# A change to a kernel

A Trainium2 kernel in raw Bass. Each change is traced through the code before it is run; then its result is given, and at the end why.

## The inputs

From the reference program:

~~~python
D_MODEL = 2048
BATCH = 1
SEQ = 256
DEPTH = 1
CHUNK = 64
M_HEADS = 4
M_QK_DIM = 128
M_V_DIM = 256
M_CONV = 4
A_HEADS = 8
A_HEAD_DIM = 128
A_PAST_CHUNKS = 8
A_MAX_REL = 128
D_FF = 5632
FFN_CONV = 3
EPS = 1e-6
NEG = -1e30
M_QK = M_HEADS * M_QK_DIM
M_V = M_HEADS * M_V_DIM
A_W = A_HEADS * A_HEAD_DIM
SPLITS = (M_QK, M_QK, M_V, M_V, M_HEADS, M_HEADS, A_W, A_W, A_W, D_MODEL, D_MODEL)
PROJ_WIDTH = sum(SPLITS)
kernel_name = "hybrid_mlstm_chunkattn_convffn"
_drawn_inputs = setup_inputs
def setup_inputs(seed: int = 0) -> dict:
    key = jax.random.key(seed)
    ks = jax.random.split(key, 24)
    f32 = jnp.float32
    def nrm(k, shape, scale):
        return jax.random.normal(k, shape, f32) * scale
    return {
        "x": nrm(ks[0], (BATCH, SEQ, D_MODEL), 1.0),
        "norm_mix": 1.0 + nrm(ks[1], (DEPTH, D_MODEL), 0.02),
        "w_in": nrm(ks[2], (DEPTH, D_MODEL, PROJ_WIDTH), D_MODEL ** -0.5),
        "conv_qk_w": nrm(ks[3], (DEPTH, M_CONV, 2 * M_QK), M_CONV ** -0.5),
        "conv_qk_b": nrm(ks[4], (DEPTH, 2 * M_QK), 0.02),
        "b_igate": nrm(ks[5], (DEPTH, M_HEADS), 0.1),
        "b_fgate": jnp.linspace(3.0, 6.0, M_HEADS, dtype=f32)[None, :] + nrm(ks[6], (DEPTH, M_HEADS), 0.1),
        "m_norm": 1.0 + nrm(ks[7], (DEPTH, M_V), 0.02),
        "rel_bias": nrm(ks[8], (DEPTH, A_HEADS, 2 * A_MAX_REL + 1), 0.5),
        "gate_bias": nrm(ks[9], (DEPTH, 2, D_MODEL), 0.02),
        "w_branch_m": nrm(ks[10], (DEPTH, M_V, D_MODEL), M_V ** -0.5),
        "w_branch_a": nrm(ks[11], (DEPTH, A_W, D_MODEL), A_W ** -0.5),
        "w_out": nrm(ks[12], (DEPTH, D_MODEL, D_MODEL), D_MODEL ** -0.5),
        "norm_ffn": 1.0 + nrm(ks[13], (DEPTH, D_MODEL), 0.02),
        "w_up": nrm(ks[14], (DEPTH, D_MODEL, 2 * D_FF), D_MODEL ** -0.5),
        "conv_ffn_w": nrm(ks[15], (DEPTH, FFN_CONV, D_FF), FFN_CONV ** -0.5),
        "conv_ffn_b": nrm(ks[16], (DEPTH, D_FF), 0.02),
        "w_down": nrm(ks[17], (DEPTH, D_FF, D_MODEL), D_FF ** -0.5),
        "norm_final": 1.0 + nrm(ks[18], (D_MODEL,), 0.02),
    }
def setup_inputs(seed=0):
    import zlib
    import numpy as np
    out = dict(_drawn_inputs(seed))
    spreads = {}
    factors = {'norm_mix': 4.713,
     'conv_qk_b': 64.0,
     'b_igate': 200.0,
     'm_norm': 22.757,
     'gate_bias': 8.0,
     'norm_ffn': 10.454,
     'conv_ffn_b': 15.061,
     'norm_final': 22.861}
    for name, (base, spread) in spreads.items():
        noise = np.random.default_rng([zlib.crc32(name.encode()), seed]).standard_normal(out[name].shape)
        drawn = base * np.exp(spread * noise) if base else spread * noise
        out[name] = __import__('jax').numpy.asarray(drawn.astype(out[name].dtype))
    for name, factor in factors.items():
        out[name] = (out[name] * factor).astype(out[name].dtype)
    return out
~~~

## The kernel

This version passes the check below. Parts that the changes do not touch are left out, as marked.

~~~python
from contextlib import ExitStack
import concourse.bass as bass
from concourse import mybir
F32 = mybir.dt.float32
F32R = mybir.dt.float32r
ALU = mybir.AluOpType
ACT = mybir.ActivationFunctionType
AX_X = mybir.AxisListType.X
P = 128
CHUNK = 64
EPS = 1e-6
BIG = 1e30
COLS = 256
TILE_K = 8
AHEAD = 2
HALF_K = TILE_K // 2
RAW_SLOTS = 4
HALF_SLOTS = 2 * AHEAD
WARM_UP = 26
class OwnSteps:
    def __init__(self, eng, sem):
        self.eng, self.sem, self.base, self.count = eng, sem, 0, 0
    def add(self, ins):
        ins.then_inc(self.sem, 1)
        self.count += 1
    def settle(self):
        self.eng.wait_ge(self.sem, self.base + self.count)
    def enter(self, i, per):
        self.loop_base, self.per = self.base + self.count, per
        self.base, self.count = self.loop_base + i * per, 0
    def leave(self, times):
        assert self.count == self.per, (self.count, self.per)
        self.base, self.count = self.loop_base + times * self.per, 0
def hybrid_block(nc, x, norm_mix, w_in, conv_qk_w, conv_qk_b, b_igate, b_fgate, m_norm, rel_bias, gate_bias,
                 w_branch_m, w_branch_a, w_out, norm_ffn, w_up, conv_ffn_w, conv_ffn_b, w_down, norm_final, out):
    _, S, D = x.shape
    D_FF = w_down.shape[1]
    M_H = b_igate.shape[1]
    M_V = m_norm.shape[1]
    M_QK = conv_qk_w.shape[2] // 2
    DK, DV = M_QK // M_H, M_V // M_H
    A_H = rel_bias.shape[1]
    A_W = w_branch_a.shape[1]
    DH = A_W // A_H
    REL = rel_bias.shape[2]
    A_MAX_REL = REL // 2
    TT = S // P
    KD, KV, KF = D // P, M_V // P, D_FF // P
# ... lines 49 to 51 left out
    at = 0
# ... lines 53 to 57 left out
    DOWN_TILES = [TILE_K] * (KF // TILE_K) + [KF % TILE_K]
    NDT = len(DOWN_TILES)
    M_IT, A_IT, G_IT, B_IT, O_IT, U_IT, D_IT = 2, A_H // 2, 2, 4, 4, D_FF // COLS, 4
# ... lines 61 to 66 left out
    LAST_TILE, LAST_GROUP = t, g
    A_GATES = 3 * A_IT
    def place(name, i):
        t0, g0, tiles, groups = seg[name]
        return t0 + i * tiles, g0 + i * groups
    tpad = nc.dram_tensor("tpad_scratch", (A_H, 3 * P), F32, kind="Internal")
    x2_dram = nc.dram_tensor("x2_scratch", (P, KD * S), F32, kind="Internal").ap()
    with ExitStack() as ctx:
        def sb(name, shape, dt=F32):
            return ctx.enter_context(nc.sbuf_tensor(name, shape, dt))
        def sem(name):
            return ctx.enter_context(nc.semaphore(name))
        def region(kib, *sets):
            made = []
            for one in sets:
                with ExitStack() as s:
                    made += [s.enter_context(nc.sbuf_tensor(n, shape, dt)) for n, shape, dt in one]
            ctx.enter_context(nc.sbuf_tensor(f"hold_{made[0].name}", [P, kib * 256], F32))
            return made
# ... lines 86 to 89 left out
        stages = region(
# ... lines 91 to 103 left out
            [("hm_values", [P, KV, 2 * S], F32), ("mo_sum", [P, 2, 2, S], F32), ("conv_in", [P, 2, S + 4], F32),
             ("hold_f", [P, hm_size - 4 * S - 2 * (S + 4)], F32),
             ("mv", [P, TT, 2 * DV], F32), ("conv_out", [P, 2, S], F32), ("mq", [P, 2, S], F32), ("mk", [P, 2, S], F32),
             ("decay", [P, 2, 3 * P], F32), ("mprobs", [P, 2, 3 * P], F32), ("inv", [P, 2, S], F32),
             ("hval", [P, 2, 2, S], F32), ("hsq", [P, 2, 2, S], F32), ("pick", [M_H, M_H, P], F32),
             ("g_row", [M_H, S], F32), ("m_row", [M_H, S], F32), ("future", [P, P], F32)],
            [("hold_g", [P, 2 * hm_size + TT * 2 * DV + 6 * S], F32), ("wif_parts", [P, KD, 2, P], F32R)],
            [("act_parts", [P, KF, 2 * S], F32R), ("u_conv_in", [P, 2, S + 2], F32), ("u_conv_out", [P, 2, S], F32),
             ("u_silu", [P, 2, S], F32)])
        named = {r.name: r for r in stages}
        hm_parts, ha_parts, gates, merged_parts = (named[n] for n in ("hm_parts", "ha_parts", "gates", "merged_parts"))
        hm_values = named["hm_values"]
        x_rows, wif_raw, wif_parts, x_again, x_stage = (named[n] for n in ("x_rows", "wif_raw", "wif_parts", "x_again", "x_stage"))
# ... lines 117 to 119 left out
        scores, probs_t, mo_sum, conv_in, mv = (named[n] for n in ("scores", "probs_t", "mo_sum", "conv_in", "mv"))
        conv_out, mq, mk, decay, mprobs = (named[n] for n in ("conv_out", "mq", "mk", "decay", "mprobs"))
        inv, hval, hsq, pick, g_row, m_row = (named[n] for n in ("inv", "hval", "hsq", "pick", "g_row", "m_row"))
        future = named["future"]
        act_parts, u_conv_in, u_conv_out, u_silu = (named[n] for n in ("act_parts", "u_conv_in", "u_conv_out", "u_silu"))
        ident = sb("ident", [P, P])
        ones = sb("ones", [P, S])
        lows = sb("lows", [P, 2, 2, S])
        sums = sb("sums", [P, 2, 2, S])
# ... lines 129 to 134 left out
        main = ctx.enter_context(nc.psum_tensor("main", [P, 2, 2, 512], F32))
        aux = ctx.enter_context(nc.psum_tensor("aux", [P, 4, 512], F32))
        def row_bank(f):
            return aux[:, f, :] if f < 4 else main[:, f // 2 - 2, f % 2, :]
# ... lines 139 to 145 left out
        hi_ready, lo_ready, half_used, low_copied, group_summed = (
            sem(n) for n in ("hi_ready", "lo_ready", "half_used", "low_copied", "group_summed"))
        pool_const, wif_hi, wif_lo, vec_t, vec_ready, rel_pad = (
            sem(n) for n in ("pool_const", "wif_hi", "wif_lo", "vec_t", "vec_ready", "rel_pad"))
# ... lines 150 to 154 left out
        first_tap, conv_done, mqk_ready, mqk_done, decay_ready, mprob_ready, mnum_done, floor_ready = (
            sem(n) for n in ("first_tap", "conv_done", "mqk_ready", "mqk_done", "decay_ready", "mprob_ready",
                            "mnum_done", "floor_ready"))
        h_ready, hsq_ready, mss_done, mrms_ready, mo_ready, hm_ready, hm_hi, hm_lo, eps_ready, inv_ready = (
            sem(n) for n in ("h_ready", "hsq_ready", "mss_done", "mrms_ready", "mo_ready", "hm_ready", "hm_hi", "hm_lo",
                            "eps_ready", "inv_ready"))
        a_scored, a_max, a_exp, a_prob, a_turned, a_copied, a_out, ha_hi, ha_lo, gate_done = (
            sem(n) for n in ("a_scored", "a_max", "a_exp", "a_prob", "a_turned", "a_copied", "a_out", "ha_hi", "ha_lo",
                            "gate_done"))
        merged_ready, merged_hi, merged_lo, xs_copied, x2_sq, h2_hi, h2_lo, acc_ready, ss_done, rms_ready, r_ready = (
            sem(n) for n in ("merged_ready", "merged_hi", "merged_lo", "xs_copied", "x2_sq", "h2_hi", "h2_lo",
                            "acc_ready", "ss_done", "rms_ready", "r_ready"))
        u_scaled, u_tap, u_conv, u_act, u_silu_done, act_hi, act_lo = (
            sem(n) for n in ("u_scaled", "u_tap", "u_conv", "u_act", "u_silu_done", "act_hi", "act_lo"))
        x3_ready, x3_sq, x3_final, fin_ss, fin_rms, fin_r, rows_turned, rows_a, rows_v = (
            sem(n) for n in ("x3_ready", "x3_sq", "x3_final", "fin_ss", "fin_rms", "fin_r", "rows_turned", "rows_a",
                            "rows_v"))
        act_own, dve_own, pool_own = sem("act_own"), sem("dve_own"), sem("pool_own")
        V_MIX, V_FFN, V_FIN, V_CW, V_CB, V_MN, V_GB = 0, 16, 32, 48, 80, 88, 96
        V_UW, V_UB = P, P + 3 * KF
        def vcol(c):
            return vec[:, bass.ds(c, 1)]
        def turn_bank(k):
            return (main[:, 1, k % 6, :] if k % 6 < 2 else aux[:, k % 6 - 2, :])[:, 0:S]
        diag = r_bc[:].rearrange("p (t q) -> p t q", t=TT)
        block = ctx.enter_context(nc.Block())
        def tile_rows(j_in_seg, name):
            return DOWN_TILES[j_in_seg % NDT] if name == "D" else TILE_K
        @block.sync
        def _(sp):
            xr = x[0].rearrange("(t p) d -> p t d", p=P)
            sp.dma_start(vec_rows[V_MIX:V_MIX + KD, 0, :], norm_mix[0].rearrange("(r p) -> r p", p=P)).then_inc(mix_in, 16)
            for k in range(2 * TT):
                tt, half = k % 2, slice(k // 2 * (D // 2), (k // 2 + 1) * (D // 2))
                sp.dma_start(x_rows[:, tt, half], xr[:, tt, half]).then_inc(x_in[k], 16)
            def load(n, j, w, k0, kn, col):
                if not (isinstance(n, int) and n < RAW_SLOTS):
                    sp.wait_ge(lo_ready, 2 * (n - RAW_SLOTS + 1))
                src = w[0, k0 * P:(k0 + kn) * P, bass.ds(col, COLS)].rearrange("(k p) c -> p k c", p=P)
                sp.dma_start(raw[:, j % RAW_SLOTS, 0:kn, :], src).then_inc(w_loaded[j % RAW_SLOTS], 16)
            def load_group(n, j, w, col, count=2):
                for k in range(count):
                    load(n + k, j + k, w, k * TILE_K, TILE_K, col)
            def load_vectors():
                for r0, ap in ((V_FFN, norm_ffn[0].rearrange("(r p) -> r p", p=P)),
                               (V_FIN, norm_final.rearrange("(r p) -> r p", p=P)),
                               (V_CW, conv_qk_w[0].rearrange("k (r p) -> (k r) p", p=P)),
                               (V_CB, conv_qk_b[0].rearrange("(r p) -> r p", p=P)), (V_MN, m_norm[0].rearrange("(r p) -> r p", p=P)),
                               (V_GB, gate_bias[0].rearrange("k (r p) -> (k r) p", p=P))):
                    sp.dma_start(vec_rows[r0:r0 + ap.shape[0], 0, :], ap).then_inc(vec_in, 16)
                cw = conv_ffn_w[0].rearrange("k (r p) -> (k r) p", p=P)
                sp.dma_start(vec_rows[0:2 * KF, 1, :], cw[0:2 * KF, :]).then_inc(vec_in, 16)
                sp.dma_start(vec_rows[0:KF, 2, :], cw[2 * KF:3 * KF, :]).then_inc(vec_in, 16)
                sp.dma_start(vec_rows[KF:2 * KF, 2, :], conv_ffn_b[0].rearrange("(r p) -> r p", p=P)).then_inc(vec_in, 16)
# ... lines 209 to 245 left out
            for f in range(8):
                tt, q = f % 2, f // 2
                sp.wait_ge(rows_a if f % 2 == 0 else rows_v, f // 2 + 1)
                sp.dma_start(outr[:, tt, q * 512:(q + 1) * 512], rows_out[:, tt, q * 512:(q + 1) * 512]).then_inc(rows_stored, 16)
            sp.wait_ge(rows_stored, 8 * 16)
        @block.gpsimd
        def _(pool):
# ... lines 253 to 255 left out
            nc.gpsimd.affine_select(out=ident[:], in_=ident[:], compare_op=ALU.not_equal, fill=1.0, base=0,
                                    pattern=[[-1, P]], channel_multiplier=1).then_inc(pool_const, 1)
            own.add(nc.gpsimd.memset(wif_raw[:], 0.0))
            own.settle()
            wi = w_in[0].rearrange("(k p) c -> p k c", p=P)
            with nc.allow_non_contiguous_dma(reason="four columns of each gate"):
                pool.dma_start(wif_raw[:, :, 0:M_H], wi[:, :, offset["mi"]:offset["mi"] + M_H]).then_inc(wif_in, 16)
                pool.dma_start(wif_raw[:, :, 32:32 + M_H], wi[:, :, offset["mf"]:offset["mf"] + M_H]).then_inc(wif_in, 16)
                pool.dma_start(if_bias[0:M_H, 0:1], b_igate.rearrange("a h -> h a")).then_inc(wif_in, 16)
                pool.dma_start(if_bias[32:32 + M_H, 0:1], b_fgate.rearrange("a h -> h a")).then_inc(wif_in, 16)
            pool.dma_start(rel_rows[:, 0:REL], rel_bias[0]).then_inc(rel_in, 16)
            for buf, value in ((future, 0.0), (pick, 0.0), (ones, 1.0)):
                own.add(nc.gpsimd.memset(buf[:], value))
            own.settle()
            nc.gpsimd.affine_select(out=future[:], in_=future[:], compare_op=ALU.is_ge, fill=BIG, base=0,
                                    pattern=[[1, P]], channel_multiplier=-1).then_inc(pool_const, 1)
            nc.gpsimd.affine_select(out=pick[:], in_=pick[:], compare_op=ALU.not_equal, fill=1.0, base=0,
                                    pattern=[[-1, M_H], [0, P]], channel_multiplier=1).then_inc(pool_const, 1)
            pool.wait_ge(rel_pad, 1)
            pool.dma_start(tpad.ap(), rel_rows[:]).then_inc(tpad_out, 16)
            pool.wait_ge(tpad_out, 16)
            pool.wait_ge(x_turned, KD)
            pool.wait_ge(wif_lo, 1)
            for b in range(2):
                src = bass.AP(tensor=tpad, offset=1 + P * b, ap=[[1, P], [3 * P, A_H], [1, P]])
                pool.dma_start(hankel[:, :, b, :], src).then_inc(hankel_in, 16)
            pool.wait_ge(hankel_in, 32)
            for part, b in ((0, 0), (1, 1), (2, 0)):
                own.add(nc.gpsimd.tensor_copy(bias_qk[:, :, part * P:(part + 1) * P], hankel[:, :, b, ::-1]))
            own.settle()
            for part in (0, 2):
                nc.gpsimd.memset(bias_qk[0:CHUNK, :, part * P + CHUNK:(part + 1) * P], -BIG).then_inc(bias_ready, 1)
            for i in range(M_IT):
                for h in range(2):
                    pool.wait_ge(inv_ready, i + 1)
                    own.add(nc.gpsimd.tensor_tensor(hval[:, h], hval[:, h], inv[:, h:h + 1, :].to_broadcast([P, 2, S]), ALU.mult))
                    own.settle()
                    pool.wait_ge(mo_ready, 2 * i + h + 1)
                    nc.gpsimd.tensor_tensor(hm_values[:, 4 * i + 2 * h:4 * i + 2 * h + 2, 0:S], hval[:, h],
                                            mo_sum[:, h], ALU.mult).then_inc(hm_ready, 1)
            for half in range(2):
                pool.wait_ge(merged_ready, (half + 1) * B_IT)
                for tt in range(TT):
                    pool.dma_start(x_again[:, half * B_IT:(half + 1) * B_IT, tt, :],
                                   x[0, tt * P:(tt + 1) * P, half * (D // 2):(half + 1) * (D // 2)].rearrange(
                                       "p (m c) -> p m c", c=COLS)).then_inc(x_again_in[half], 16)
            with pool.Fori(0, O_IT) as i:
                _, g = place("O", i)
                for c in range(2):
                    pool.wait_ge(group_summed, g + c + 1)
                    pool.dma_start(x2_dram[:, bass.ds((2 * i + c) * 2 * S, 2 * S)],
                                   sums[:, c].rearrange("p a s -> p (a s)")).then_inc(x2_stored[c], 16)
            for c in range(2):
                pool.wait_ge(x2_stored[c], O_IT * 16)
            pool.wait_ge(half_used, 2 * seg["D"][0])
            pool.dma_start(x3[:].rearrange("p k s -> p (k s)"), x2_dram).then_inc(x3_in, 16)
        @block.scalar
        def _(act):
            own = OwnSteps(act, act_own)
            A = nc.scalar.activation
            def ahead(name, i, j):
                t0, _, tiles, _ = seg[name]
                slot, kh = (j + AHEAD) % RAW_SLOTS, tile_rows(j + AHEAD, name) // 2
                act.wait_ge(w_loaded[slot], 16 * ((t0 + j + AHEAD) // RAW_SLOTS + 1) + i * (16 * tiles // RAW_SLOTS))
                for f in range(2):
                    act.wait_ge(half_used, 2 * (t0 + j) + f + 1 + i * (2 * tiles))
                    A(parts[:, (2 * j + f) % HALF_SLOTS, 0:kh, 0, :], raw[:, slot, f * kh:(f + 1) * kh, :],
                      ACT.Copy).then_inc(hi_ready, 1)
            def copy_low(name, i, c, last_j, scale=1.0):
                t0, g0, tiles, groups = seg[name]
                act.wait_ge(half_used, 2 * (t0 + last_j + 1) + i * (2 * tiles))
                A(lows[:, c % 2], main[:, c % 2, :, S:2 * S], ACT.Copy, scale=scale).then_inc(low_copied, 1)
            def summed(name, i, c):
                _, g0, _, groups = seg[name]
                act.wait_ge(group_summed, g0 + c + 1 + i * groups)
# ... lines 331 to 354 left out
            def gates_low():
                act.wait_ge(if_done, 1)
                A(if_low_sb[:], aux[0:64, 0, S:2 * S], ACT.Copy).then_inc(if_low, 1)
            def gates_log():
                act.wait_ge(z_ready, 1)
                own.add(A(abs_row[:], z_row[:], ACT.Abs))
                own.settle()
                own.add(A(log_row[:], abs_row[:], ACT.Exp, scale=-1.0))
                own.settle()
                A(log_row[:], log_row[:], ACT.Ln, bias=1.0).then_inc(log_term, 1)
            def turn_c():
                act.wait_ge(c_turned, 1)
                A(ccol, aux[:, 1, 0:TT * M_H], ACT.Copy).then_inc(c_ready, 1)
            for i in range(M_IT):
                def first_taps(which):
                    summed("M", i, which)
                    for c in range(2):
                        ch = M_H * which + 2 * i + c
                        A(conv_out[:, c, :], conv_in[:, c, 4:4 + S], ACT.Identity, scale=vcol(V_CW + 3 * 8 + ch),
                          bias=vcol(V_CB + ch)).then_inc(first_tap, 1)
                def conv_silu(which):
                    act.wait_ge(conv_done, 2 * i + which + 1)
                    A((mq, mk)[which][:], conv_out[:], ACT.Silu).then_inc(mqk_ready, 1)
                def decays():
                    for h in range(2):
                        act.wait_ge(mqk_done, 2 * i + h + 1)
                        hd = 2 * i + h
                        own.add(A(decay[:, h, 0:S], aux[:, 2 + h, 0:S], ACT.Exp, bias=ccol[:, hd:hd + 1], scale=-1.0))
                        A(decay[:, h, S:S + P], aux[:, 2 + h, S:S + P], ACT.Exp, bias=ccol[:, M_H + hd:M_H + hd + 1],
                          scale=-1.0).then_inc(decay_ready, 1)
# ... lines 385 to 433 left out
            def gate(name, i, c, index):
                summed(name, i, c)
                for k in range(2):
                    A(gates[:, bass.ds(2 * index + k, 1), :], sums[:, 0, k:k + 1, :], ACT.Sigmoid,
                      bias=vcol(2 * index + k + V_GB)).then_inc(gate_done, 1)
# ... lines 439 to 467 left out
            with act.Fori(0, G_IT) as i:
                for c in range(2):
                    ahead("G", i, 2 * c)
                    for k in range(2):
                        both, values = (buf[:, bass.ds(4 * i + 2 * c + k, 1), :] for buf in (hm_parts, hm_values))
                        A(both[:, :, S:2 * S], values[:, :, 0:S], ACT.Copy,
                          scale=vcol(4 * i + 2 * c + k + V_MN)).then_inc(hm_hi, 1)
                    ahead("G", i, 2 * c + 1)
                    copy_low("G", i, c, 2 * c + 1)
                    gate("G", i, c, 2 * i + c + A_GATES)
            act.wait_ge(ha_lo, A_IT)
            with act.Fori(0, B_IT) as i:
                for c in range(2):
# ... lines 481 to 484 left out
                    act.wait_ge(merged_ready, 2 * i + c + 1)
                    A(merged_parts[:, bass.ds(4 * i + 2 * c, 2), 0:S], sums[:, 0], ACT.Copy).then_inc(merged_hi, 1)
            act.wait_ge(x_again_in[0], TT * 16)
            with act.Fori(0, O_IT) as i:
                for c in range(2):
                    A(x_stage[:].rearrange("p t (o c) -> p o t c", o=1), x_again[:, bass.ds(2 * i + c, 1), :, :], ACT.Copy).then_inc(xs_copied, 1)
                    ahead("O", i, 2 * c)
                    ahead("O", i, 2 * c + 1)
                    copy_low("O", i, c, 2 * c + 1)
                    summed("O", i, c)
                    for k in range(2):
                        A(h_parts[:, bass.ds(4 * i + 2 * c + k, 1), 0:S], sums[:, c, k:k + 1, :], ACT.Copy,
                          scale=vcol(4 * i + 2 * c + k + V_FFN)).then_inc(h2_hi, 1)
                    A(squares[:], sums[:, c], ACT.Square).then_inc(x2_sq, 1)
                act.wait_ge(x_again_in[1], TT * 16)
            def up(i, first):
# ... lines 501 to 515 left out
                act.wait_ge(u_act, i + 1)
                A(act_parts[:, bass.ds(2 * i, 2), 0:S], sums[:, 1], ACT.Copy).then_inc(act_hi, 1)
            up(0, True)
            with act.Fori(1, U_IT) as i:
                up(i, False)
            def down(i, last):
                for c in range(2):
                    for k in range(NDT):
                        j = NDT * c + k
                        if not (last and j >= 2 * NDT - AHEAD):
                            ahead("D", i, j)
                    copy_low("D", i, c, NDT * (c + 1) - 1)
                    act.wait_ge(x3_ready, 2 * i + c + 1)
                    A(squares[:], x3[:, bass.ds(4 * i + 2 * c, 2), :], ACT.Square).then_inc(x3_sq, 1)
# ... lines 530 to 540 left out
        def _(dve):
            own = OwnSteps(dve, dve_own)
            V = nc.vector
            def ahead(name, i, j):
                t0, _, tiles, _ = seg[name]
                slot, kh = (j + AHEAD) % RAW_SLOTS, tile_rows(j + AHEAD, name) // 2
                for f in range(2):
                    dve.wait_ge(hi_ready, 2 * (t0 + j + AHEAD) + f + 1 + i * (2 * tiles))
                    place = parts[:, (2 * j + f) % HALF_SLOTS, 0:kh]
                    V.tensor_tensor(place[:, :, 1, :], raw[:, slot, f * kh:(f + 1) * kh, :],
                                    place[:, :, 0, :].bitcast(F32), ALU.subtract).then_inc(lo_ready, 1)
            def add_group(name, i, c, dst, scale=1.0):
                _, g0, _, groups = seg[name]
                dve.wait_ge(low_copied, g0 + c + 1 + i * groups)
                V.scalar_tensor_tensor(dst, main[:, c % 2, :, 0:S], scale, lows[:, c % 2], ALU.mult, ALU.add).then_inc(group_summed, 1)
            def summed(name, i, c):
                _, g0, _, groups = seg[name]
                dve.wait_ge(group_summed, g0 + c + 1 + i * groups)
# ... lines 559 to 582 left out
            def gate_rows():
                dve.wait_ge(if_low, 1)
                own.add(V.tensor_tensor(if_sum[:], aux[0:64, 0, 0:S], if_low_sb[:], ALU.add))
                own.settle()
                own.add(V.tensor_scalar(li_row[:], if_sum[0:M_H, :], if_bias[0:M_H, 0:1], None, ALU.add))
                V.tensor_scalar(z_row[:], if_sum[32:32 + M_H, :], if_bias[32:32 + M_H, 0:1], None, ALU.add).then_inc(z_ready, 1)
            def running_rows():
                dve.wait_ge(log_term, 1)
                own.add(V.scalar_tensor_tensor(z_row[:], z_row[:], 0.0, log_row[:], ALU.min, ALU.subtract))
                own.settle()
                dve.wait_ge(pool_const, 3)
                own.add(V.tensor_tensor_scan(abs_row[:], ones[0:M_H, :], z_row[:], 0.0, ALU.mult, ALU.add))
                own.settle()
                V.tensor_tensor(li_row[:], li_row[:], abs_row[:], ALU.subtract).then_inc(c_row_ready, 1)
                dve.wait_ge(c_row_ready, 1)
                own.add(V.tensor_tensor_scan(g_row[:], li_row[:], li_row[:], -3e38, ALU.max, ALU.max))
                own.settle()
                V.tensor_tensor(m_row[:], abs_row[:], g_row[:], ALU.add).then_inc(c_row_ready, 1)
            for i in range(M_IT):
                def conv(which):
                    for k, tap in enumerate((2, 1, 0)):
                        for c in range(2):
# ... lines 605 to 609 left out
                            if tap == 0 and c == 1:
                                ins.then_inc(conv_done, 1)
                            else:
                                own.add(ins)
# ... lines 614 to 626 left out
                add_group("M", i, 2, mv[:, :, 0:DV])
                ahead("M", i, 6)
                for h in range(2):
                    dve.wait_ge(decay_ready, 2 * i + h + 1)
                    V.scalar_tensor_tensor(mprobs[:, h], aux[:, h, 0:3 * P], DK ** -0.5, decay[:, h], ALU.mult,
                                           ALU.mult).then_inc(mprob_ready, 1)
                ahead("M", i, 7)
                add_group("M", i, 3, mv[:, :, DV:2 * DV])
                ahead("M", i, 8)
                for h in range(2):
                    dve.wait_ge(floor_ready, 2 * i + h + 1)
                    if i:
                        dve.wait_ge(hm_ready, M_H // 2)
                    own.add(V.scalar_tensor_tensor(inv[:, h, :], aux[:, 2 + h, 0:S], -1.0, inv[:, h, :], ALU.mult, ALU.max))
                    own.settle()
# ... lines 642 to 645 left out
                    V.tensor_tensor(hval[:, h], aux[:, h, :].rearrange("p (v s) -> p v s", v=2),
                                    inv[:, h:h + 1, :].to_broadcast([P, 2, S]), ALU.mult).then_inc(h_ready, 1)
                ahead("M", i, 9)
                if i:
                    dve.wait_ge(hm_ready, M_H // 2)
                add_group("M", i, 4, mo_sum[:, 0])
                ahead("M", i, 10)
                dve.wait_ge(mrms_ready, i + 1)
                V.reciprocal(inv[:], inv[:]).then_inc(inv_ready, 1)
                ahead("M", i, 11)
# ... lines 656 to 703 left out
            with dve.Fori(0, B_IT) as i:
                own.enter(i, 4)
                for c in range(2):
# ... lines 707 to 711 left out
                    own.settle()
                    V.tensor_tensor(sums[:, 0], sums[:, 0], sums[:, 1], ALU.add).then_inc(merged_ready, 1)
                    dve.wait_ge(merged_hi, 2 * i + c + 1)
                    dst = merged_parts[:, bass.ds(4 * i + 2 * c, 2), :]
                    V.tensor_tensor(dst[:, :, S:2 * S], sums[:, 0], dst[:, :, 0:S].bitcast(F32), ALU.subtract).then_inc(merged_lo, 1)
                    dve.wait_ge(merged_lo, 2 * i + c + 1)
            own.leave(B_IT)
            with dve.Fori(0, O_IT) as i:
                for c in range(2):
                    ahead("O", i, 2 * c)
                    ahead("O", i, 2 * c + 1)
                    add_group("O", i, c, sums[:, c])
                    for k in range(2):
                        dve.wait_ge(h2_hi, 4 * i + 2 * c + k + 1)
                        dst = h_parts[:, bass.ds(4 * i + 2 * c + k, 1), :]
                        V.scalar_tensor_tensor(dst[:, :, S:2 * S], sums[:, c, k:k + 1, :], vcol(4 * i + 2 * c + k + V_FFN),
# ... lines 728 to 736 left out
            def up(i, first):
# ... lines 738 to 745 left out
                summed("U", i, 0)
                V.tensor_tensor(u_conv_in[:, :, 2:2 + S], sums[:, 0], r_two, ALU.mult).then_inc(u_scaled, 1)
                for c in range(2):
                    dve.wait_ge(u_tap, 2 * i + c + 1)
# ... lines 750 to 805 left out
        def _(pe):
            mm = nc.tensor.matmul
            def multiply(name, i, j, moving, k0, first, last, rows_so_far=None, high=0):
                t0, g0, tiles, groups = seg[name]
                hi = slice(high, high + S)
                kh, c = tile_rows(j, name) // 2, group_of(name, j)
                for f in range(2):
                    pe.wait_ge(lo_ready, 2 * (t0 + j) + f + 1 + i * (2 * tiles))
                    if rows_so_far:
                        rows_so_far(k0 + (f + 1) * kh)
                    if f == 0 and first and not (isinstance(i, int) and g0 + c - 1 + i * groups <= 0):
                        pe.wait_ge(group_summed, g0 + c - 1 + i * groups)
                    for k in range(kh):
                        for b in range(2):
                            w = parts[:, (2 * j + f) % HALF_SLOTS, k, :, b * P:(b + 1) * P]
                            start, stop = first and f == 0 and k == 0, last and f == 1 and k == kh - 1
                            bank, move = main[:, c % 2, b, :], moving[:, k0 + f * kh + k, :]
                            if stop:
                                mm(bank[:, hi], w[:, 1, :], move[:, hi], start=False, stop=False)
                                ins = mm(bank, w[:, 0, :], move, start=start, stop=True)
                            else:
                                mm(bank, w[:, 0, :], move, start=start, stop=False)
                                ins = mm(bank[:, hi], w[:, 1, :], move[:, hi], start=False, stop=False)
                    ins.then_inc(half_used, 1)
            def multiply_rows(name, i, j, k0, first, last):
                t0, g0, tiles, groups = seg[name]
                c = group_of(name, j)
                for f in range(2):
                    pe.wait_ge(lo_ready, 2 * (t0 + j) + f + 1 + i * (2 * tiles))
                    if f == 0 and first:
                        pe.wait_ge(group_summed, g0 + c - 1 + i * groups)
                    for k in range(HALF_K):
                        kk = k0 + f * HALF_K + k
                        for b in range(TT):
                            w = parts[:, (2 * j + f) % HALF_SLOTS, k].rearrange("p a c -> p (a c)")
                            stop, bank = last and f == 1 and k == HALF_K - 1, main[:, c % 2, b, :]
                            hi, lo = (h_parts[:, kk, a * S + b * P:a * S + (b + 1) * P] for a in range(2))
                            if stop:
                                mm(bank[:, 0:COLS], lo, w[:, 0:COLS], start=False, stop=False)
                                ins = mm(bank, hi, w, start=False, stop=True)
                            else:
                                mm(bank, hi, w, start=first and f == 0 and k == 0, stop=False)
                                ins = mm(bank[:, 0:COLS], lo, w[:, 0:COLS], start=False, stop=False)
                    ins.then_inc(half_used, 1)
            def group_of(name, j):
                return j // NDT if name == "D" else j if name == "B" else j // 2
            def project(name, i, c, moving=None):
                for k in range(2):
                    if moving is None:
                        multiply_rows(name, i, 2 * c + k, k * TILE_K, k == 0, k == 1)
                    else:
                        multiply(name, i, 2 * c + k, moving, k * TILE_K, k == 0, k == 1)
# ... lines 858 to 862 left out
            def turn(ks):
                for k in ks:
                    if k == 5:
                        pe.wait_ge(vec_ready, 1)
                    if k >= 6:
                        pe.wait_ge(h_lo, k - 5)
                    for tt in range(TT):
                        ins = mm(turn_bank(k)[:, tt * P:(tt + 1) * P], x_rows[:, tt, k * P:(k + 1) * P], diag[:, tt, :],
                                 start=True, stop=True)
                    ins.then_inc(x_turned, 1)
            pe.wait_ge(diag_ready, TT)
            turn(range(0, 8))
            for i in range(M_IT):
                if i == 0:
                    def follow(ready):
                        if ready > HALF_K:
                            turn(range(ready, min(ready + HALF_K, KD)) if ready >= 2 * HALF_K else range(0))
                        pe.wait_ge(h_lo, ready)
# ... lines 881 to 900 left out
                if i == 0:
                    pe.wait_ge(c_row_ready, 2)
                    for tt in range(TT):
                        ins = nc.tensor.transpose(aux[:, 1, tt * M_H:(tt + 1) * M_H], li_row[:, tt * P:(tt + 1) * P],
                                                  ident[0:M_H, 0:M_H])
                    ins.then_inc(c_turned, 1)
                pe.wait_ge(mqk_ready, 2 * i + 2)
                if i == 0:
                    pe.wait_ge(c_ready, 1)
                    pe.wait_ge(pool_const, 3)
                for h in range(2):
                    mm(aux[:, h, 0:S], mk[:, h, 0:P], mq[:, h, :], start=True, stop=True)
                    mm(aux[:, h, S:S + P], mk[:, h, P:S], mq[:, h, P:S], start=True, stop=True)
                    hd = 2 * i + h
                    mm(aux[:, 2 + h, 0:S], pick[:, hd, :], g_row[:], start=True, stop=False)
                    mm(aux[:, 2 + h, 0:P], ident[:], future[:], start=False, stop=True)
                    mm(aux[:, 2 + h, S:S + P], pick[:, hd, :], g_row[:, P:S], start=True, stop=False)
                    mm(aux[:, 2 + h, S:S + P], ident[:], future[:], start=False, stop=True).then_inc(mqk_done, 1)
                multiply_rows("M", i, 7, TILE_K, False, True)
                multiply("M", i, 8, h_parts, 0, True, False)
                for h in range(2):
# ... lines 922 to 924 left out
                    mm(aux[:, 2 + h, S:2 * S], pick[:, 2 * i + h, :], m_row[:], start=True, stop=True)
                    pe.wait_ge(group_summed, 6 * i + 3 + h)
                    for v in range(2):
                        dst = aux[:, h, v * S:(v + 1) * S]
                        cols = slice(h * DV + v * P, h * DV + (v + 1) * P)
                        mm(dst, mv[:, 0, cols], mprobs[:, h, 0:S], start=True, stop=False)
                        ins = mm(dst[:, P:S], mv[:, 1, cols], mprobs[:, h, S:S + P], start=False, stop=True)
                    ins.then_inc(mnum_done, 1)
                multiply("M", i, 9, h_parts, TILE_K, False, True)
                multiply("M", i, 10, h_parts, 0, True, False)
                for h in range(2):
                    pe.wait_ge(hsq_ready, 2 * i + h + 1)
                    mm(aux[:, 2, h * S:(h + 1) * S], ones[:, 0:P], hsq[:, h, 0, :], start=True, stop=False)
                    ins = mm(aux[:, 2, h * S:(h + 1) * S], ones[:, 0:P], hsq[:, h, 1, :], start=False, stop=True)
                ins.then_inc(mss_done, 1)
                multiply("M", i, 11, h_parts, TILE_K, False, True)
            with pe.Fori(0, A_IT) as i:
                project("A", i, 0, h_parts)
                project("A", i, 1, h_parts)
                project("A", i, 2)
                pe.wait_ge(group_summed, seg["A"][1] + 2 + 6 * i)
                for h in range(2):
                    mm(aux[:, h, 0:P], aq[:, h, 0:P], ak[:, h, 0:P], start=True, stop=True)
# ... lines 948 to 950 left out
                for h in range(2):
                    pe.wait_ge(a_prob, 2 * i + h + 1)
                    for q in range(3):
                        ins = nc.tensor.transpose(aux[:, 2 + h, q * P:(q + 1) * P], scores[:, h, q * P:(q + 1) * P], ident[:])
                    ins.then_inc(a_turned, 1)
                multiply("A", i, 9, h_parts, TILE_K, False, True)
                multiply("A", i, 10, h_parts, 0, True, False)
                pe.wait_ge(a_copied, 2 * i + 2)
                pe.wait_ge(group_summed, seg["A"][1] + 3 + 6 * i)
                for h in range(2):
                    dst = aux[:, 0, h * S:(h + 1) * S]
                    mm(dst, av[:, 0, h * P:(h + 1) * P], probs_t[:, h, 0:S], start=True, stop=False)
                    ins = mm(dst[:, P:S], av[:, 1, h * P:(h + 1) * P], probs_t[:, h, S:S + P], start=False, stop=True)
                ins.then_inc(a_out, 1)
                multiply("A", i, 11, h_parts, TILE_K, False, True)
            with pe.Fori(0, G_IT) as i:
                for c in range(2):
                    project("G", i, c, h_parts)
            pe.wait_ge(hm_lo, KV)
            pe.wait_ge(ha_lo, A_IT)
            with pe.Fori(0, B_IT) as i:
# ... lines 972 to 976 left out
            with pe.Fori(0, O_IT) as i:
                for c in range(2):
                    if c == 0:
                        pe.wait_ge(merged_lo, B_IT)
                    multiply("O", i, 2 * c, merged_parts, 0, True, False)
                    if c == 0:
                        pe.wait_ge(merged_lo, 2 * B_IT)
                    pe.wait_ge(xs_copied, 2 * i + c + 1)
                    for b in range(2):
                        for tt in range(TT):
                            mm(main[:, c % 2, b, tt * P:(tt + 1) * P], x_stage[:, tt, b * P:(b + 1) * P], ident[:],
                               start=False, stop=False, skip_group_check=True)
                    multiply("O", i, 2 * c + 1, merged_parts, TILE_K, False, True)
            pe.wait_ge(h2_lo, KD // 2)
            multiply("U", 0, 0, h_parts, 0, True, False)
            pe.wait_ge(h2_lo, KD)
            multiply("U", 0, 1, h_parts, TILE_K, False, True)
            pe.wait_ge(acc_ready, 2 * O_IT)
            mm(aux[:, 0, 0:S], ones[:, 0:P], acc[:, 0, :], start=True, stop=False)
            mm(aux[:, 0, 0:S], ones[:, 0:P], acc[:, 1, :], start=False, stop=True).then_inc(ss_done, 1)
            project("U", 0, 1, h_parts)
            with pe.Fori(1, U_IT) as i:
# ... lines 999 to 1007 left out
            def turn_rows(f):
                tt, q = f % 2, f // 2
                for c in range(4):
                    ins = nc.tensor.transpose(row_bank(f)[:, c * P:(c + 1) * P], x3[:, 4 * q + c, tt * P:(tt + 1) * P], ident[:])
                ins.then_inc(rows_turned, 1)
# ... lines 1013 to 1024 left out
_INS = ["x", "norm_mix", "w_in", "conv_qk_w", "conv_qk_b", "b_igate", "b_fgate", "m_norm", "rel_bias", "gate_bias",
        "w_branch_m", "w_branch_a", "w_out", "norm_ffn", "w_up", "conv_ffn_w", "conv_ffn_b", "w_down", "norm_final"]
def kernel(**inputs):
# ... lines 1028 to 1033 left out
    for name in _INS:
        a = _np.ascontiguousarray(inputs[name])
        arrays[f"in_{name}_dram"] = a
        args.append(nc.dram_tensor(f"in_{name}_dram", a.shape, _mybir.dt.from_np(a.dtype), kind="ExternalInput").ap())
    shape = arrays["in_x_dram"].shape
    args.append(nc.dram_tensor("out_0_dram", shape, _mybir.dt.float32, kind="ExternalOutput").ap())
# ... lines 1040 to 1043 left out
~~~

## The check

Each version is built for the chip and then run in the instruction-level simulator with its race detector on. The run must end, and the outputs must be finite and agree with the reference within bounds. A version can fail by a data race, a semaphore race, a deadlock, NaN or inf, wrong values, a read of memory that it has not written, or a refusal by the build. The simulator fills memory that was never written with NaN and refuses most reads of bytes that still belong to an earlier tile.

## Change 1, to the kernel above

~~~diff
--- before.py
+++ after.py
@@ -3,6 +3,7 @@
 from concourse import mybir
 F32 = mybir.dt.float32
 F32R = mybir.dt.float32r
+BF16 = mybir.dt.bfloat16
 ALU = mybir.AluOpType
 ACT = mybir.ActivationFunctionType
 AX_X = mybir.AxisListType.X
@@ -106,7 +107,7 @@
              ("mv", [P, TT, 2 * DV], F32), ("conv_out", [P, 2, S], F32), ("mq", [P, 2, S], F32), ("mk", [P, 2, S], F32),
              ("decay", [P, 2, 3 * P], F32), ("mprobs", [P, 2, 3 * P], F32), ("inv", [P, 2, S], F32),
              ("hval", [P, 2, 2, S], F32), ("hsq", [P, 2, 2, S], F32), ("pick", [M_H, M_H, P], F32),
-             ("g_row", [M_H, S], F32), ("m_row", [M_H, S], F32), ("future", [P, P], F32)],
+             ("g_row", [M_H, S], F32), ("m_row", [M_H, S], F32), ("future", [P, P], BF16), ("ident_half", [P, P], BF16)],
             [("hold_g", [P, 2 * hm_size + TT * 2 * DV + 6 * S], F32), ("wif_parts", [P, KD, 2, P], F32R)],
             [("act_parts", [P, KF, 2 * S], F32R), ("u_conv_in", [P, 2, S + 2], F32), ("u_conv_out", [P, 2, S], F32),
              ("u_silu", [P, 2, S], F32)])
@@ -120,7 +121,7 @@
         scores, probs_t, mo_sum, conv_in, mv = (named[n] for n in ("scores", "probs_t", "mo_sum", "conv_in", "mv"))
         conv_out, mq, mk, decay, mprobs = (named[n] for n in ("conv_out", "mq", "mk", "decay", "mprobs"))
         inv, hval, hsq, pick, g_row, m_row = (named[n] for n in ("inv", "hval", "hsq", "pick", "g_row", "m_row"))
-        future = named["future"]
+        future, ident_half = (named[n] for n in ("future", "ident_half"))
         act_parts, u_conv_in, u_conv_out, u_silu = (named[n] for n in ("act_parts", "u_conv_in", "u_conv_out", "u_silu"))
         ident = sb("ident", [P, P])
         ones = sb("ones", [P, S])
@@ -155,9 +156,9 @@
         first_tap, conv_done, mqk_ready, mqk_done, decay_ready, mprob_ready, mnum_done, floor_ready = (
             sem(n) for n in ("first_tap", "conv_done", "mqk_ready", "mqk_done", "decay_ready", "mprob_ready",
                             "mnum_done", "floor_ready"))
-        h_ready, hsq_ready, mss_done, mrms_ready, mo_ready, hm_ready, hm_hi, hm_lo, eps_ready, inv_ready = (
+        h_ready, hsq_ready, mss_done, mrms_ready, mo_ready, hm_ready, hm_hi, hm_lo, eps_ready, inv_ready, hsq_summed = (
             sem(n) for n in ("h_ready", "hsq_ready", "mss_done", "mrms_ready", "mo_ready", "hm_ready", "hm_hi", "hm_lo",
-                            "eps_ready", "inv_ready"))
+                            "eps_ready", "inv_ready", "hsq_summed"))
         a_scored, a_max, a_exp, a_prob, a_turned, a_copied, a_out, ha_hi, ha_lo, gate_done = (
             sem(n) for n in ("a_scored", "a_max", "a_exp", "a_prob", "a_turned", "a_copied", "a_out", "ha_hi", "ha_lo",
                             "gate_done"))
@@ -166,6 +167,7 @@
                             "acc_ready", "ss_done", "rms_ready", "r_ready"))
         u_scaled, u_tap, u_conv, u_act, u_silu_done, act_hi, act_lo = (
             sem(n) for n in ("u_scaled", "u_tap", "u_conv", "u_act", "u_silu_done", "act_hi", "act_lo"))
+        xt_done, x2_ready = sem("xt_done"), sem("x2_ready")
         x3_ready, x3_sq, x3_final, fin_ss, fin_rms, fin_r, rows_turned, rows_a, rows_v = (
             sem(n) for n in ("x3_ready", "x3_sq", "x3_final", "fin_ss", "fin_rms", "fin_r", "rows_turned", "rows_a",
                             "rows_v"))
@@ -264,11 +266,13 @@
                 pool.dma_start(if_bias[0:M_H, 0:1], b_igate.rearrange("a h -> h a")).then_inc(wif_in, 16)
                 pool.dma_start(if_bias[32:32 + M_H, 0:1], b_fgate.rearrange("a h -> h a")).then_inc(wif_in, 16)
             pool.dma_start(rel_rows[:, 0:REL], rel_bias[0]).then_inc(rel_in, 16)
-            for buf, value in ((future, 0.0), (pick, 0.0), (ones, 1.0)):
+            for buf, value in ((future, 0.0), (ident_half, 0.0), (pick, 0.0), (ones, 1.0)):
                 own.add(nc.gpsimd.memset(buf[:], value))
             own.settle()
             nc.gpsimd.affine_select(out=future[:], in_=future[:], compare_op=ALU.is_ge, fill=BIG, base=0,
                                     pattern=[[1, P]], channel_multiplier=-1).then_inc(pool_const, 1)
+            nc.gpsimd.affine_select(out=ident_half[:], in_=ident_half[:], compare_op=ALU.not_equal, fill=1.0, base=0,
+                                    pattern=[[-1, P]], channel_multiplier=1).then_inc(pool_const, 1)
             nc.gpsimd.affine_select(out=pick[:], in_=pick[:], compare_op=ALU.not_equal, fill=1.0, base=0,
                                     pattern=[[-1, M_H], [0, P]], channel_multiplier=1).then_inc(pool_const, 1)
             pool.wait_ge(rel_pad, 1)
@@ -287,6 +291,9 @@
                 nc.gpsimd.memset(bias_qk[0:CHUNK, :, part * P + CHUNK:(part + 1) * P], -BIG).then_inc(bias_ready, 1)
             for i in range(M_IT):
                 for h in range(2):
+                    pool.wait_ge(hsq_ready, 2 * i + h + 1)
+                    nc.gpsimd.tensor_tensor(hsq[:, h, 0], hsq[:, h, 0], hsq[:, h, 1], ALU.add).then_inc(hsq_summed, 1)
+                for h in range(2):
                     pool.wait_ge(inv_ready, i + 1)
                     own.add(nc.gpsimd.tensor_tensor(hval[:, h], hval[:, h], inv[:, h:h + 1, :].to_broadcast([P, 2, S]), ALU.mult))
                     own.settle()
@@ -300,9 +307,8 @@
                                    x[0, tt * P:(tt + 1) * P, half * (D // 2):(half + 1) * (D // 2)].rearrange(
                                        "p (m c) -> p m c", c=COLS)).then_inc(x_again_in[half], 16)
             with pool.Fori(0, O_IT) as i:
-                _, g = place("O", i)
-                for c in range(2):
-                    pool.wait_ge(group_summed, g + c + 1)
+                for c in range(2):
+                    pool.wait_ge(x2_ready, 2 * i + c + 1)
                     pool.dma_start(x2_dram[:, bass.ds((2 * i + c) * 2 * S, 2 * S)],
                                    sums[:, c].rearrange("p a s -> p (a s)")).then_inc(x2_stored[c], 16)
             for c in range(2):
@@ -491,7 +497,7 @@
                     ahead("O", i, 2 * c)
                     ahead("O", i, 2 * c + 1)
                     copy_low("O", i, c, 2 * c + 1)
-                    summed("O", i, c)
+                    act.wait_ge(x2_ready, 2 * i + c + 1)
                     for k in range(2):
                         A(h_parts[:, bass.ds(4 * i + 2 * c + k, 1), 0:S], sums[:, c, k:k + 1, :], ACT.Copy,
                           scale=vcol(4 * i + 2 * c + k + V_FFN)).then_inc(h2_hi, 1)
@@ -590,7 +596,7 @@
                 dve.wait_ge(log_term, 1)
                 own.add(V.scalar_tensor_tensor(z_row[:], z_row[:], 0.0, log_row[:], ALU.min, ALU.subtract))
                 own.settle()
-                dve.wait_ge(pool_const, 3)
+                dve.wait_ge(pool_const, 4)
                 own.add(V.tensor_tensor_scan(abs_row[:], ones[0:M_H, :], z_row[:], 0.0, ALU.mult, ALU.add))
                 own.settle()
                 V.tensor_tensor(li_row[:], li_row[:], abs_row[:], ALU.subtract).then_inc(c_row_ready, 1)
@@ -721,6 +727,11 @@
                     ahead("O", i, 2 * c)
                     ahead("O", i, 2 * c + 1)
                     add_group("O", i, c, sums[:, c])
+                    summed("O", i, c)
+                    dve.wait_ge(xt_done, 2 * i + c + 1)
+                    V.tensor_tensor(sums[:, c], sums[:, c], aux[:, c, :].rearrange("p (k s) -> p k s", k=2),
+                                    ALU.add).then_inc(x2_ready, 1)
+                    dve.wait_ge(x2_ready, 2 * i + c + 1)
                     for k in range(2):
                         dve.wait_ge(h2_hi, 4 * i + 2 * c + k + 1)
                         dst = h_parts[:, bass.ds(4 * i + 2 * c + k, 1), :]
@@ -907,15 +918,15 @@
                 pe.wait_ge(mqk_ready, 2 * i + 2)
                 if i == 0:
                     pe.wait_ge(c_ready, 1)
-                    pe.wait_ge(pool_const, 3)
+                    pe.wait_ge(pool_const, 4)
                 for h in range(2):
                     mm(aux[:, h, 0:S], mk[:, h, 0:P], mq[:, h, :], start=True, stop=True)
                     mm(aux[:, h, S:S + P], mk[:, h, P:S], mq[:, h, P:S], start=True, stop=True)
                     hd = 2 * i + h
                     mm(aux[:, 2 + h, 0:S], pick[:, hd, :], g_row[:], start=True, stop=False)
-                    mm(aux[:, 2 + h, 0:P], ident[:], future[:], start=False, stop=True)
+                    mm(aux[:, 2 + h, 0:P], ident_half[:], future[:], start=False, stop=True)
                     mm(aux[:, 2 + h, S:S + P], pick[:, hd, :], g_row[:, P:S], start=True, stop=False)
-                    mm(aux[:, 2 + h, S:S + P], ident[:], future[:], start=False, stop=True).then_inc(mqk_done, 1)
+                    mm(aux[:, 2 + h, S:S + P], ident_half[:], future[:], start=False, stop=True).then_inc(mqk_done, 1)
                 multiply_rows("M", i, 7, TILE_K, False, True)
                 multiply("M", i, 8, h_parts, 0, True, False)
                 for h in range(2):
@@ -933,9 +944,8 @@
                 multiply("M", i, 9, h_parts, TILE_K, False, True)
                 multiply("M", i, 10, h_parts, 0, True, False)
                 for h in range(2):
-                    pe.wait_ge(hsq_ready, 2 * i + h + 1)
-                    mm(aux[:, 2, h * S:(h + 1) * S], ones[:, 0:P], hsq[:, h, 0, :], start=True, stop=False)
-                    ins = mm(aux[:, 2, h * S:(h + 1) * S], ones[:, 0:P], hsq[:, h, 1, :], start=False, stop=True)
+                    pe.wait_ge(hsq_summed, 2 * i + h + 1)
+                    ins = mm(aux[:, 2, h * S:(h + 1) * S], ones[:, 0:P], hsq[:, h, 0, :], start=True, stop=True)
                 ins.then_inc(mss_done, 1)
                 multiply("M", i, 11, h_parts, TILE_K, False, True)
             with pe.Fori(0, A_IT) as i:
@@ -981,12 +991,13 @@
                     multiply("O", i, 2 * c, merged_parts, 0, True, False)
                     if c == 0:
                         pe.wait_ge(merged_lo, 2 * B_IT)
+                    multiply("O", i, 2 * c + 1, merged_parts, TILE_K, False, True)
                     pe.wait_ge(xs_copied, 2 * i + c + 1)
                     for b in range(2):
                         for tt in range(TT):
-                            mm(main[:, c % 2, b, tt * P:(tt + 1) * P], x_stage[:, tt, b * P:(b + 1) * P], ident[:],
-                               start=False, stop=False, skip_group_check=True)
-                    multiply("O", i, 2 * c + 1, merged_parts, TILE_K, False, True)
+                            ins = nc.tensor.transpose(aux[:, c, b * S + tt * P:b * S + (tt + 1) * P],
+                                                      x_stage[:, tt, b * P:(b + 1) * P], ident[:])
+                    ins.then_inc(xt_done, 1)
             pe.wait_ge(h2_lo, KD // 2)
             multiply("U", 0, 0, h_parts, 0, True, False)
             pe.wait_ge(h2_lo, KD)
~~~

### Trace

1. The hunks in order.
 - `BF16` is added.
 - `future` becomes bf16 and `ident_half` [P,P] bf16 joins its set. The unpacking follows.
 - New semaphores: `hsq_summed`, `xt_done`, `x2_ready`.
 - Pool: a memset and an `affine_select` for `ident_half`, giving one more `pool_const`. There is an in-place add on `hsq[:, h, 0]` per head. The x2 store waits on `x2_ready`.
 - Scalar: `summed("O", i, c)` becomes a wait on `x2_ready`.
 - Vector: `pool_const` 4, then in O a wait on `xt_done` and an add of `aux[:, c, :]` into `sums[:, c]`.
 - Tensor: `pool_const` 4, bf16 mask matmuls, one `hsq` matmul per head, and x transposes into aux banks 0 and 1 after the second tile instead of accumulation into `main`.

2. Space. The old `future` took 128*4 = 512 bytes per partition. The new pair takes 256 + 256 = 512. Both sit last in their set, so the byte range is the same and no alias with another set changes.

3. Constants. Pool memsets `future`, `ident_half`, `pick` and `ones`, then `own.settle()` waits for all of them before any `affine_select`. `pool_const` goes 1 (`ident`), 2 (`future`), 3 (`ident_half`), 4 (`pick`). Could a reader still stop at 3 and miss `pick`? The two printed waits for 3, in `running_rows` and before the score matmuls, both become 4. A hidden wait for 1 would still mean `ident`.

4. Mask matmul. `mm(aux[:, 2 + h, 0:P], ident_half[:], future[:], start=False, ...)` has both operands bf16 and an fp32 PSUM output, which is legal. The fill 1e30 lies inside bf16's range, rounds by under half a percent, and 0 and 1 are exact. The preceding `pick` matmul with start=True wrote columns 0:S and set their bits, so the mask accumulates. The second `start=True` at S:S+P clears the bank's bits but keeps the data, and nothing accumulates on 0:S afterwards. Scalar then computes exp(-(g + 1e30) + bias) = 0 for masked entries, so the rounding does not show.

5. The `hsq` sum. For i=0, h=0 Pool waits `hsq_ready` 1, adds two [P,256] fp32 slices and raises `hsq_summed` to 1. h=1 gives 2, and i=1 gives 3 and 4. Tensor waits for `2 * i + h + 1`, which matches. Pool is the only incrementer. Both operands are SBUF, as the engine requires. Every element is read and written by the same core in its own partition, in place at the same address.

6. May the next trip's `hsq` writer overrun Pool's read of `hsq[:, h, 1]`? The writer's lines are hidden. Pool's read ends before `hsq_summed`, Tensor's matmul waits for that, and `mss_done` comes from that matmul. A guard built on `mss_done` or anything after it (`mrms_ready`, `inv_ready`, `hm_ready`) therefore covers Pool too. The former direct Tensor reads had to be covered by the same chain. Vector's i=1 wait for `hm_ready` 2 also precedes the new `hval`, from which `hsq` is presumably formed.

7. Is there a cycle through Pool? Before its M loop Pool waits for `rel_pad`, `x_turned` KD and `wif_lo`. The turns finish while Tensor follows h_parts in its first M tiles. `wif_lo` precedes the gate rows and so `c_row_ready` 2, which Tensor needed earlier. The `rel_pad` producer is in left-out lines, so its place cannot be confirmed. Within a trip, both sums precede `inv_ready`, and `inv_ready` depends on `mrms_ready` and `mss_done`, so the order agrees. Trip 1's sums come after Pool's `mo_ready` 2. That needs only trip 0's groups 4 and 5, and Vector already waits for `hm_ready` 2 in trip 1. No cycle shows.

8. O phase, trip i=0, c=0. Scalar copies `x_stage` (`xs_copied` 1). Tensor runs tiles 0 and 1, waits `xs_copied` 1, and transposes four blocks into aux bank 0 at columns 0, 128, 256, 384, which exactly fill 512. `ins.then_inc(xt_done, 1)` sits on the last one, and matmuls complete in order, so `xt_done` 1 covers all four. The transpose of `x_stage[:, tt, b*P:...]` gives channels on partitions and tokens at b*S + tt*P, matching `"p (k s) -> p k s"`. The old matmul with `ident` computed the same product. The `x_stage` dtype is hidden, but its earlier pairing with fp32 `ident` agrees with fp32.

9. Vector writes `sums[:, 0]` (`group_summed`), waits on that through `summed`, waits `xt_done` 1, adds the aux bank, raises `x2_ready` to 1 and waits for it. The same-engine read-after-write is thus fenced both times. The add has one PSUM input. c=1 gives 2, i=1 gives 3 and 4, and i=3 gives 7 and 8. Both consumers, Scalar and Pool, wait `2 * i + c + 1`, so neither sees the half-finished sum.

10. The transposes used to precede the `half_used` of tile 2c+1 and now follow it. Can Scalar overwrite `x_stage` for the next c while they read? `copy_low`'s `half_used` wait no longer covers them. Scalar next waits `x2_ready`, which follows Vector's `xt_done` wait, before returning to the `x_stage` copy. The reads are done by then.

11. Aux bank reuse. In trip i+1 Tensor writes bank 0 again, while its `group_summed` wait proves only `add_group`, not the aux read. Tile 0 of trip i+1 however needs `lo_ready` from Vector's `ahead("O", i, 2)`. Vector issues that after its own wait on `x2_ready` 2i+1. For bank 1, tile 2 needs `ahead("O", i+1, 0)`, issued after `x2_ready` 2i+2. Both reads are finished, with no same-bank overlap.

12. Edges of O. The last A use of aux 0 is followed by Tensor's `ha_lo` A_IT wait. Afterwards `mm(aux[:, 0, 0:S], ones...)` waits `acc_ready` 2*O_IT, past the last aux reads. The main banks now hold only the product, and `add_group` still reads them before `group_summed`.

13. `sums` reuse against the x2 store: the printed section shows no wait before `add_group`, and the likely `x2_stored` guard is in left-out lines. The store now starts at `x2_ready`, which Vector passes before those lines, so neither the count nor the order changes. Liveness: Tensor's transposes wait for `xs_copied`, raised at the top of Scalar's c trip, and that copy follows the previous `x2_ready` and the `x_again_in` waits, whose loads Pool issues before its O loop. No loop closes.

14. Weighing. The riskiest new access is the transpose placed after `half_used`, both for `x_stage` and for the aux banks. Scalar's `act.wait_ge(x2_ready, 2 * i + c + 1)` and Vector's own `x2_ready` wait ahead of the next `lo_ready` order them. The remaining doubt lies in the hidden guards of `hsq`, `rel_pad` and the store. The forecast is a pass.

Verdict before the run: it passes the check (chance of passing: 88 in 100).

### Result

The version passed the check.

## Why change 1 passed

A near version produced NaN or inf:

~~~text
NonfiniteError: dt.float32@aux_set+1024:[[2048, 128], [1, 256]]_acted has 6 nonfinite elements, 0.018310546875%
~~~

From that version to this one (the hunks that bear on the fault; 6 others are left out):

~~~diff
--- before.py
+++ after.py
@@ -265,7 +267,11 @@
                 pool.dma_start(if_bias[32:32 + M_H, 0:1], b_fgate.rearrange("a h -> h a")).then_inc(wif_in, 16)
             pool.dma_start(rel_rows[:, 0:REL], rel_bias[0]).then_inc(rel_in, 16)
-            for buf, value in ((pick, 0.0), (ones, 1.0)):
+            for buf, value in ((future, 0.0), (ident_half, 0.0), (pick, 0.0), (ones, 1.0)):
                 own.add(nc.gpsimd.memset(buf[:], value))
             own.settle()
+            nc.gpsimd.affine_select(out=future[:], in_=future[:], compare_op=ALU.is_ge, fill=BIG, base=0,
+                                    pattern=[[1, P]], channel_multiplier=-1).then_inc(pool_const, 1)
+            nc.gpsimd.affine_select(out=ident_half[:], in_=ident_half[:], compare_op=ALU.not_equal, fill=1.0, base=0,
+                                    pattern=[[-1, P]], channel_multiplier=1).then_inc(pool_const, 1)
             nc.gpsimd.affine_select(out=pick[:], in_=pick[:], compare_op=ALU.not_equal, fill=1.0, base=0,
                                     pattern=[[-1, M_H], [0, P]], channel_multiplier=1).then_inc(pool_const, 1)
@@ -285,14 +291,4 @@
                 nc.gpsimd.memset(bias_qk[0:CHUNK, :, part * P + CHUNK:(part + 1) * P], -BIG).then_inc(bias_ready, 1)
             for i in range(M_IT):
-                for h in range(2):
-                    pool.wait_ge(decay_ready, 2 * i + h + 1)
-                    for at in (0, S):
-                        ins = nc.gpsimd.affine_select(out=decay[:, h, at:at + P], in_=decay[:, h, at:at + P],
-                                                      compare_op=ALU.is_ge, fill=0.0, base=0, pattern=[[1, P]],
-                                                      channel_multiplier=-1)
-                        if at:
-                            ins.then_inc(decay_masked, 1)
-                        else:
-                            own.add(ins)
                 for h in range(2):
                     pool.wait_ge(hsq_ready, 2 * i + h + 1)
@@ -923,11 +919,13 @@
                 if i == 0:
                     pe.wait_ge(c_ready, 1)
-                    pe.wait_ge(pool_const, 2)
+                    pe.wait_ge(pool_const, 4)
                 for h in range(2):
                     mm(aux[:, h, 0:S], mk[:, h, 0:P], mq[:, h, :], start=True, stop=True)
                     mm(aux[:, h, S:S + P], mk[:, h, P:S], mq[:, h, P:S], start=True, stop=True)
                     hd = 2 * i + h
-                    mm(aux[:, 2 + h, 0:S], pick[:, hd, :], g_row[:], start=True, stop=True)
-                    mm(aux[:, 2 + h, S:S + P], pick[:, hd, :], g_row[:, P:S], start=True, stop=True).then_inc(mqk_done, 1)
+                    mm(aux[:, 2 + h, 0:S], pick[:, hd, :], g_row[:], start=True, stop=False)
+                    mm(aux[:, 2 + h, 0:P], ident_half[:], future[:], start=False, stop=True)
+                    mm(aux[:, 2 + h, S:S + P], pick[:, hd, :], g_row[:, P:S], start=True, stop=False)
+                    mm(aux[:, 2 + h, S:S + P], ident_half[:], future[:], start=False, stop=True).then_inc(mqk_done, 1)
                 multiply_rows("M", i, 7, TILE_K, False, True)
                 multiply("M", i, 8, h_parts, 0, True, False)
~~~

The delicate place is the causal mask ahead of `ACT.Exp` in `decays()`. Pool fills `future` with `BIG` where the column is below the partition. `mm(aux[:, 2 + h, 0:P], ident_half[:], future[:], start=False, stop=True)` adds it to `g_row` in PSUM, so a masked entry becomes exp of about -1e30, which is 0. For unmasked entries `g_row` is the running maximum of `li_row`, so the exponent is at most about zero. Rounding 1e30 to bf16 changes neither result.

The near version ran the exponential on plain `g_row` and zeroed the future entries afterwards, with Pool's `affine_select` on `decay`. Its message names `aux_set+1024`, 128 partitions by 256 columns, `_acted`. Element 1024 is 2 banks of 512, so it is `aux[:, 2, 0:S]`, the h = 0 input of that exponential. Six of 32768 elements were nonfinite, which is the printed 0.0183 percent. A later source's `ccol` had exceeded an earlier query's running maximum by more than fp32 exp can hold. The check stops on the intermediate inf, although the select would have replaced it. The rule comes from the message; the cause comes from the code. Which `i` it was is not printed.

In O, the two `x2_ready` waits order the aux reads and the `x_stage` reuse.

On a chip. No chip run of this version is shown, and a pass in the simulator leaves that open.

The trace in hindsight. The forecast was right. Step 4 decided the part that the near version broke: it put the mask before the exponential and got 0, though it did not say that an unmasked entry would overflow. Step 14 ranked the moved transpose as riskiest, while the evidence of a nearby failure concerns the mask; steps 8 to 12 do close the transpose by printed waits. Steps 6 (writer of `hsq`), 7 (producer of `rel_pad`), 8 (dtype of `x_stage`) and 13 (guard of the x2 store) rested on left-out lines. The passing run settles these doubts for the simulator: no race, deadlock or refusal was reported.

To carry over. When a causal mask moves across an exponential, check the size of the unmasked argument at the entries to be discarded: a mask applied afterwards comes too late if the check inspects the activation's own output.
